# A change to a kernel

A Trainium2 kernel in Tile for eight cores. Each change is traced through the code before it is run; then its result is given, and at the end why.

## The inputs

From the reference program:

~~~python
D_MODEL = 2048
BATCH = 1
SEQ = 256
DEPTH = 1
CTX_LEN = 256
GRID_W = 64
SSM_EXPAND = 2
D_INNER = SSM_EXPAND * D_MODEL
SSM_HEAD_DIM = 64
SSM_HEADS = D_INNER // SSM_HEAD_DIM
SSM_GROUPS = 8
HEADS_PER_GROUP = SSM_HEADS // SSM_GROUPS
SSM_STATE = 128
SSM_CONV = 5
CHUNK = 128
CONV_DIM = D_INNER + 2 * SSM_GROUPS * SSM_STATE
D_CF = D_MODEL
CF_KERNEL = 31
D_FF = -(-8 * D_MODEL // (3 * 256)) * 256
EPS = 1e-6
OFF_Z = D_INNER
OFF_XBC = OFF_Z + CONV_DIM
OFF_DT = OFF_XBC + 2 * SSM_HEADS
OFF_GLU = OFF_DT + 2 * D_CF
D_IN_TOTAL = OFF_GLU + 2 * D_MODEL
kernel_name = "hybrid_ssd_conformer_dit_block"
_first_inputs = setup_float32
_narrow_inputs = setup_float32
~~~

The reference program's inputs, by name, type and shape, before any split over the cores:

~~~text
x: bfloat16 [1, 256, 2048]
c: bfloat16 [1, 2048]
ctx: bfloat16 [1, 256, 2048]
c_ctx: bfloat16 [2048]
w_mod: bfloat16 [1, 2048, 12288]
b_mod: bfloat16 [1, 12288]
norm_mix: bfloat16 [1, 2048]
w_in: bfloat16 [1, 2048, 18560]
ssm_conv_w: bfloat16 [1, 5, 6144]
ssm_conv_b: bfloat16 [1, 6144]
dt_bias: bfloat16 [1, 2, 64]
a_log: bfloat16 [1, 2, 64]
d_skip: bfloat16 [1, 64]
ssm_norm: bfloat16 [1, 4096]
cf_conv_w: bfloat16 [1, 31, 2048]
cf_conv_b: bfloat16 [1, 2048]
cf_ln_g: bfloat16 [1, 2048]
cf_ln_b: bfloat16 [1, 2048]
w_proj_a: bfloat16 [1, 4096, 2048]
w_proj_b: bfloat16 [1, 2048, 2048]
w_out: bfloat16 [1, 2048, 2048]
norm_ffn: bfloat16 [1, 2048]
w_ffn_gate: bfloat16 [1, 2048, 5632]
w_ffn_up: bfloat16 [1, 2048, 5632]
w_ffn_down: bfloat16 [1, 5632, 2048]
norm_final: bfloat16 [2048]
~~~

## The kernel

This version passes the check below. Parts that the changes do not touch are left out, as marked.

~~~python
from concourse import mybir, bass
import contextlib
AX = ("core_a", "core_b", "hbm")
def input_shard_spec():
    col = (None, None, AX)
    return {
        "ctx": (None, AX, None), "w_proj_a": col, "w_proj_b": col, "w_out": col,
        "w_ffn_gate": col, "w_ffn_up": col, "w_ffn_down": col,
        "ssm_norm": (None, AX), "d_skip": (None, AX),
        "dt_bias": col, "a_log": col, "cf_conv_w": col,
        "cf_conv_b": (None, AX), "cf_ln_g": (None, AX), "cf_ln_b": (None, AX),
        "norm_ffn": (None, AX), "norm_final": (AX,),
    }
def kernel(tc, ins, outs):
    nc = tc.nc
    bf = mybir.dt.bfloat16
    f32 = mybir.dt.float32
    A = mybir.AluOpType
    F = mybir.ActivationFunctionType
    X = mybir.AxisListType.X
    G = [list(range(8))]
    ds = bass.ds
    V, S, PE, GP, SP = nc.vector, nc.scalar, nc.tensor, nc.gpsimd, nc.sync
    EPS = 1e-6
    with contextlib.ExitStack() as es:
# ... lines 26 to 28 left out
        psum = es.enter_context(tc.psum_pool(name="ps", bufs=1))
        E = mybir.EngineType
        es.enter_context(tc.manual_schedule(engines={E.PE, E.DVE, E.Activation, E.Pool, E.SP}))
        def big(name):
            return psum.tile([128, 512], f32, name=name, tag="big", bufs=6)
        def small(shape, dt, name):
            return psum.tile(shape, dt, name=name, tag="small", bufs=2)
        def wt(shape, name):
            return wpool.tile(shape, bf, name=name, tag="w", bufs=8)
        def at_(shape, dt, name, tag, bufs):
            return apool.tile(shape, dt, name=name, tag=tag, bufs=bufs)
        def L8(shape, name, dt=bf):
            return at_(shape, dt, name, "L8", 5)
        def J4(shape, name, dt=bf):
            return at_(shape, dt, name, "J4", 4)
        def T2(shape, name, dt=f32):
            return at_(shape, dt, name, "T2", 4)
        def T1(shape, name, dt=f32):
            return at_(shape, dt, name, "T1", 6)
        def ct(shape, dt, name):
            return cpool.tile(shape, dt, name=name)
        class Exchange:
            count = 0
            def __init__(self, *every):
                Exchange.count += 1
                self.every = list(every)
                self.block = tc.collective(replica_groups=G, shared_outs=self.every, sems=len(every), stream="s%d" % (Exchange.count % 4))
                self.cc = self.block.__enter__()
                self.n = 0
            def send(self, mine):
                cc, e, sem = self.cc, self.every[self.n], self.cc.sems[self.n]
                inc = cc.remote_dma_broadcast_einops(e, mine, remote_sem=sem, repeat="R p f -> S p R f")
                cc.wait_inc(sem, inc, acquire=[e])
                self.n += 1
                if self.n == len(self.every):
                    self.block.__exit__(None, None, None)
        def fl(ap):
            return ap.rearrange("p a b -> p (a b)")
        mall = ct([128, 8, 8], f32, "mall")
        hce, hxe = wt([128, 2, 8, 256], "hce"), wt([128, 8, 512], "hxe")
        xmod = Exchange(hce[:, 0], mall[:], hce[:, 1], hxe[:])
# ... lines 70 to 72 left out
        def ld1(out, in_):
            n = len(hist)
            if n > 11 and n % 2 == 0:
                SP.dma_start(out=dummy[:, n // 2 % 16:n // 2 % 16 + 1], in_=hist[n - DEPTH])
            SP.dma_start(out=out, in_=in_)
            hist.append(out[0:1, 0:1, 0:4])
        def ld(out, in_):
            n = out.shape[1]
            if n < 2:
                ld1(out, in_)
                return
            ld1(out[:, 0:n // 2], in_[:, 0:n // 2])
            ld1(out[:, n // 2:n], in_[:, n // 2:n])
        pr2 = ct([52, 128], bf, "pr2")
        alg = ct([128, 16], bf, "alg")
        S.dma_start(out=pr2[0:16], in_=ins["c"][0].rearrange("(k p) -> k p", p=128))
        S.dma_start(out=pr2[16:32], in_=ins["c_ctx"][:].rearrange("(k p) -> k p", p=128))
        S.dma_start(out=pr2[32:48], in_=ins["norm_mix"][0].rearrange("(k p) -> k p", p=128))
        S.dma_start(out=pr2[48:52], in_=ins["ssm_norm"][0].rearrange("(k p) -> k p", p=128))
        x_v = ins["x"][0].rearrange("(t p) d -> p t d", p=128)
        raw = J4([64, 2048], "raw")
        SP.dma_start(out=raw[0:32], in_=ins["ctx"][0])
        pid = nc.sync.partition_id()
        SP.dma_start(out=raw[32:64], in_=ins["x"][0, ds(pid * 32, 32), :])
        w_mod = ins["w_mod"][0].rearrange("(k p) (s c) -> p k s c", p=128, s=6)
        wm0 = [wt([128, 16, 256], "wm0%d" % s) for s in range(2)]
        def ldm(s, q):
            ld1(wm0[s][:, 8 * q:8 * q + 8], w_mod[:, 8 * q:8 * q + 8, s, ds(pid * 256, 256)])
# ... lines 101 to 103 left out
        SP.dma_start(out=pbm[:], in_=ins["b_mod"][0].rearrange("(s d) -> s d", s=6)[:, ds(pid * 256, 256)])
        ldm(1, 1)
        cw = ct([6, 768], bf, "cw")
        dtb = ct([128, 16], bf, "dtb")
        dsk = ct([128, 8], bf, "dsk")
# ... lines 109 to 112 left out
        w_in = ins["w_in"][0].rearrange("(k p) c -> p k c", p=128)
        wxs = [wt([128, 8, 512], "wxs%d" % q) for q in range(2)]
        ident = ct([128, 128], bf, "ident")
        V.memset(ident[:], 0.0)
        GP.affine_select(out=ident[:], in_=ident[:], compare_op=A.not_equal, fill=1.0, base=0, pattern=[[-1, 128]], channel_multiplier=1)
        ones = ct([128, 128], bf, "ones")
        V.memset(ones[:], 1.0)
        onesf = ct([128, 128], f32, "onesf")
        V.memset(onesf[:], 1.0)
        identf = ct([128, 128], f32, "identf")
        mhalf = ct([128, 4], f32, "mhalf")
        V.memset(mhalf[:], -0.5)
        V.tensor_copy(identf[:], ident[:])
# ... lines 126 to 129 left out
        for (o, n, src) in ((0, 512, pidg * 512), (512, 128, 4096 + pidg * 128), (640, 128, 5120 + pidg * 128)):
            GP.dma_start(out=cw[0:5, o:o + n], in_=ins["ssm_conv_w"][0, :, ds(src, n)])
            GP.dma_start(out=cw[5:6, o:o + n], in_=ins["ssm_conv_b"][:, ds(src, n)])
        def tri(name, mult, step, op):
            t = ct([128, 128], bf, name)
# ... lines 135 to 142 stand in the diff
                PE.matmul(pw[:], ones[:], ones[:], start=True, stop=True)
        sc = ct([128, 16, 2], bf, "sc")
        pt2p = small([128, 52], bf, "pt2p")
        pt2 = ct([128, 52], f32, "pt2")
        PE.transpose(pt2p[:], pr2[:], ident[0:52, 0:52])
        V.tensor_copy(pt2[:], pt2p[:])
        S.activation(sc[:].rearrange("p k v -> p v k"), pt2[:, 0:32].rearrange("p (v k) -> p v k", v=2), F.Silu)
        mps = small([128, 2, 2, 2], f32, "mps")
        def mod_mm(s):
            for j in range(2):
                for k in range(16):
                    PE.matmul(mps[:, s, j], wm0[s][:, k, j * 128:(j + 1) * 128], sc[:, k],
                              start=(s == 1 and j == 0 and k == 0), stop=(s == 0 and j == 1 and k == 15))
        ss = ct([64, 2], f32, "ss")
        rr = ct([64, 1], f32, "rr")
        junk = J4([64, 2048], "junk")
# ... lines 159 to 170 stand in the diff
        xmod.send(fl(hsh[0][:, 0:8]))
        V.tensor_copy(hsh[1][:], tp[:, :, 32:64])
        mod_mm(1)
        pbmp = small([128, 2, 6], bf, "pbmp")
        for j in range(2):
            PE.transpose(pbmp[:, j], pbm[:, j * 128:(j + 1) * 128], ident[0:6, 0:6])
        mod_mm(0)
        pct = ct([128, 2, 18], f32, "pct")
        V.tensor_copy(pct[:, :, 11:17], pbmp[:])
# ... lines 180 to 186 stand in the diff
        LE = tri("LE", -1, 1, A.is_ge)
        GE = tri("GE", 1, -1, A.is_ge)
        GT = tri("GT", 1, -1, A.is_gt)
        LT = tri("LT", -1, 1, A.is_gt)
        GP.dma_start(out=dtb[:], in_=ins["dt_bias"][0].rearrange("a b -> (a b)").partition_broadcast(128))
# ... lines 192 to 201 stand in the diff
        wbc = wt([128, 16, 256], "wbc")
        for q in range(2):
            ld(wbc[:, 8 * q:8 * q + 8, 0:128], w_in[:, 8 * q:8 * q + 8, ds(8192 + pid * 128, 128)])
        wdt = ct([128, 16, 16], bf, "wdt")
        ld(wdt[:, :, 0:8], w_in[:, :, ds(10240 + pid * 8, 8)])
        ld(wdt[:, :, 8:16], w_in[:, :, ds(10304 + pid * 8, 8)])
        for q in range(2):
            ld(wbc[:, 8 * q:8 * q + 8, 128:256], w_in[:, 8 * q:8 * q + 8, ds(9216 + pid * 128, 128)])
        def load8(name, specs):
            r = []
            for q in range(2):
                w = wt([128, 8, 512], name + str(q))
                o = 0
                for (off, n) in specs:
                    if n == 512:
                        for hh in range(2):
                            ld(w[:, 4 * hh:4 * hh + 4], w_in[:, q * 8 + 4 * hh:q * 8 + 4 * hh + 4, ds(off, n)])
                    else:
                        ld(w[:, :, o:o + n], w_in[:, q * 8:q * 8 + 8, ds(off, n)])
                    o += n
                r.append(w)
            return r
        def loadk(name, src, nk=16):
            w = wt([128, nk, 256], name)
            h = nk // 2
            for q in range(2):
                ld(w[:, q * h:q * h + h], src[:, q * h:q * h + h])
            return w
        wgl = load8("wgl", [(10368 + pid * 256, 256), (12416 + pid * 256, 256)])
        xres = ct([128, 2, 256], bf, "xres")
        ld(xres[:], x_v[:, :, ds(pid * 256, 256)])
        wm = [loadk("wm%d" % s, w_mod[:, :, s, ds(pid * 256, 256)]) for s in (2, 3, 4, 5)]
        wz = load8("wz", [(pid * 512, 512)])
        wga = load8("wga", [(14464 + pid * 256, 256), (16512 + pid * 256, 256)])
        wpb = loadk("wpb", ins["w_proj_b"][0].rearrange("(k p) c -> p k c", p=128))
        pa_v = ins["w_proj_a"][0].rearrange("(k p) c -> p k c", p=128)
        wpa = [loadk("wpa%d" % q, pa_v[:, q * 16:q * 16 + 16]) for q in range(2)]
        wo = loadk("wo", ins["w_out"][0].rearrange("(k p) c -> p k c", p=128))
# ... lines 240 to 244 left out
            for q, v_ in enumerate((gv, uv)):
                wgu[p, q] = wt([128, 16, n], "wgu%d%d" % (p, q))
                for h in range(2):
                    ld(wgu[p, q][:, 8 * h:8 * h + 8], v_[:, 8 * h:8 * h + 8, 256 * p:256 * p + n])
        load_ffn(0)
# ... lines 250 to 264 stand in the diff
                                   pt2[:, 32:48].rearrange("p (r j) -> p r j", j=2), A.add, A.mult)
        def modulate(out, src, k, v, eng):
            a_, b_ = Ac[:, v, k:k + 1], mav[:, k // 2, 0, k % 2, v:v + 1]
            if eng is V:
                V.tensor_scalar(out, src, a_, b_, A.mult, A.add)
            else:
                S.activation(out, src, F.Identity, scale=a_, bias=b_)
        hTc, hTx = L8([128, 16, 256], "hTc"), L8([128, 16, 256], "hTx")
        def modulate_all(h, e, v):
            for k in range(16):
                modulate(h[:, k].rearrange("p (r t) -> p r t", r=8), e(k), k, v, V if k % 3 < 2 else S)
# ... lines 276 to 283 stand in the diff
        fdiag = ct([128, 2, 7, 128], bf, "fdiag")
        xbcT = L8([128, 6, 512], "xbcT")
        xtok = [at_([128, 2, 512], bf, "xtok%d" % s, "X2", 2) for s in range(2)]
        btok = ct([128, 4, 128], bf, "btok")
        def project_xs(s, hT):
            ps = [big("pxs") for _ in range(2)]
            for k in range(16):
                for i in range(4):
                    PE.matmul(ps[i // 2][:, (i % 2) * 256:(i % 2) * 256 + 256], wxs[k // 8][:, k % 8, i * 128:(i + 1) * 128], hT[:, k],
                              start=(k == 0 and i % 2 == 0), stop=(k == 15 and i % 2 == 1))
            for q in range(2):
                S.copy(pad[:, 2 * q:2 * q + 2, s, 2:258], ps[q][:].rearrange("p (i t) -> p i t", i=2))
        def project_bc(s, hT):
            n = 1 if s == 0 else 2
            pb = big("pb")
            for i in range(n):
                for k in range(16):
                    PE.matmul(pb[:, i * 256:i * 256 + 256], wbc[:, k, i * 128:(i + 1) * 128], hT[:, k], start=(k == 0), stop=(k == 15))
            S.copy(pad[:, 4:4 + n, s, 2:258], pb[:, 0:n * 256].rearrange("p (i t) -> p i t", i=n))
        pdt = small([128, 4, 16], f32, "pdt")
        def project_dt(s, hT):
# ... lines 305 to 328 stand in the diff
                PE.transpose(bp[:, c], xbcT[:, 4, (2 * s + c) * 128:(2 * s + c + 1) * 128], ident[:])
            xp = [psum.tile([128, 4, 128], bf, name="xp", tag="big", bufs=6) for _ in range(2)]
            for c in range(2):
                for i in range(4):
                    PE.transpose(xp[c][:, i], xbcT[:, i, (2 * s + c) * 128:(2 * s + c + 1) * 128], ident[:])
            S.copy(xtok[s][:, 0].rearrange("p (i n) -> p i n", i=4), xp[0][:])
            V.tensor_copy(btok[:, 2 * s:2 * s + 2], bp[:])
            V.tensor_copy(xtok[s][:, 1].rearrange("p (i n) -> p i n", i=4), xp[1][:])
        project_xs(0, hTc)
        pcfp = small([128, 2, 12], bf, "pcfp")
        for j in range(2):
# ... lines 340 to 346 stand in the diff
        dtr = ct([128, 4, 16], f32, "dtr")
        V.tensor_tensor(dtr[:], pdt[:], dtb[:].unsqueeze(1).to_broadcast([128, 4, 16]), A.add)
        dtt = ct([128, 4, 16], f32, "dtt")
        S.activation(dtt[:], dtr[:], F.Softplus)
        dab = ct([128, 4, 16], bf, "dab")
        V.scalar_tensor_tensor(dab[:], dtt[:], -1.0, an[:].unsqueeze(1).to_broadcast([128, 4, 16]), A.mult, A.mult)
        project_bc(0, hTc)
        rdas = {}
        for c, d in ((0, 0), (0, 1), (1, 0), (1, 1)):
            trim = LE if d == 0 else GE
            rda = T2([128, 8, 128], "rda", bf)
            (V if d == 0 else GP).tensor_tensor(
                rda[:], trim[:].unsqueeze(1).to_broadcast([128, 8, 128]),
                dab[:, 2 + c, d * 8:d * 8 + 8].unsqueeze(2).to_broadcast([128, 8, 128]), A.mult)
            rdas[c, d] = rda
# ... lines 362 to 368 stand in the diff
                PE.matmul(psm[:, slot], m[:], dab[:, c, d * 8:d * 8 + 8], start=(n == 0), stop=(n == len(terms) - 1))
        dsum(0, [(GT, 0, 0), (ones, 1, 0)])
        dsum(1, [(GT, 1, 0)])
        dsum(2, [(LT, 0, 1)])
# ... lines 373 to 382 left out
        S.activation(ex[:], psm[:], F.Exp)
        fac = ct([128, 6, 8], f32, "fac")
        V.tensor_tensor(fac[:, 0:2], ex[:, 0:2], dtt[:, 0:2, 0:8], A.mult)
        V.tensor_tensor(fac[:, 2:4], ex[:, 2:4], dtt[:, 0:2, 8:16], A.mult)
        V.tensor_tensor(fac[:, 4], ex[:, 4], dtt[:, 2, 0:8], A.mult)
        V.tensor_tensor(fac[:, 5], ex[:, 5], dtt[:, 3, 8:16], A.mult)
        def scaled(name, c, f, eng):
            t = at_([128, 8, 64], bf, name, "K1", 10)
            eng.tensor_tensor(t[:], xtok[c // 2][:, c % 2].rearrange("p (h n) -> p h n", h=8), f.unsqueeze(2).to_broadcast([128, 8, 64]), A.mult)
            return t
        Ms = {}
        def decay(c, d):
            seg = GT if d == 0 else LT
            M = at_([128, 8, 128], bf, "M%d%d" % (c, d), "M2", 4)
            for q in range(2):
                pseg = big("pseg")
                PE.matmul(pseg[:], seg[:], fl(rdas[c, d][:, 4 * q:4 * q + 4]), start=True, stop=True)
                S.activation(fl(M[:, 4 * q:4 * q + 4]), pseg[:], F.Exp)
            Ms[c, d] = M
        project_bc(1, hTx)
        decay(0, 0)
# ... lines 404 to 412 stand in the diff
            for (p_, b) in ((pv, 256), (pu, 0)):
                for k in range(16):
                    PE.matmul(p_[:, 0:256], wgl[k // 8][:, k % 8, b + j * 128:b + (j + 1) * 128], hTx[:, k], start=(k == 0), stop=(k == 15))
            th = T1([128, 256], "th")
# ... lines 417 to 442 stand in the diff
            PE.matmul(pcb[:, c], xbcT[:, 4, tk], xbcT[:, 5, tk], start=True, stop=True)
        cbms = {}
        for c in range(2):
# ... lines 446 to 462 stand in the diff
        V.scalar_tensor_tensor(a2[:], mo[:, 2], 1.0, pct[:, :, 10], A.add, A.mult)
        def masks(c):
            for d in range(2):
                cbm = cbms[c, d]
                M = Ms[c, d]
                V.tensor_tensor(M[:], M[:], cbm[:].unsqueeze(1).to_broadcast([128, 8, 128]), A.mult)
        def y_off(c):
            r = []
            tk = slice(256 + c * 128, 256 + (c + 1) * 128)
            for d in range(2):
                po = big("po")
                PE.matmul(po[:], xbcT[:, 5, tk], fl(st[c, d][:]), start=True, stop=True)
                yo = at_([128, 8, 64], bf, "yo", "yo", 4)
                V.tensor_tensor(yo[:], po[:].rearrange("p (h n) -> p h n", h=8),
                                ex[:, 6 + 2 * d + c].unsqueeze(2).to_broadcast([128, 8, 64]), A.mult)
                r.append(yo)
            return r
        def y_chunk(c, yos):
            py = big("py")
            PE.matmul(py[:], ident[:], fl(dx[c][:]), start=True, stop=False)
            for d in range(2):
                for h in range(8):
                    PE.matmul(py[:, h * 64:(h + 1) * 64], Ms[c, d][:, h], xd[c, d][:, h], start=False, stop=False)
                PE.matmul(py[:], ident[:], fl(yos[d][:]), start=False, stop=(d == 1))
            return py
        sz = ct([128, 2, 512], bf, "sz")
        def z_chunk(c):
            pz = big("pz")
            for k in range(16):
                PE.matmul(pz[:], hTx[:, k, c * 128:(c + 1) * 128], wz[k // 8][:, k % 8], start=(k == 0), stop=(k == 15))
            S.activation(sz[:, c], pz[:], F.Silu)
        gss = ct([128, 2], f32, "gss")
        def g_chunk(c, py):
            g = T1([128, 512], "g", bf)
            V.tensor_tensor(g[:], py[:], sz[:, c], A.mult)
            junk2 = T1([128, 512], "junk2", bf)
            S.activation(junk2[:], g[:], F.Square, accum_out=gss[:, c:c + 1])
            return g
        def g_T(c, g):
            gp = small([128, 4, 128], bf, "gp")
            for i in range(4):
                PE.transpose(gp[:, i], g[:, i * 128:(i + 1) * 128], ident[:])
            gT = ct([128, 514], bf, "gT%d" % c)
            V.tensor_tensor(gT[:, 0:512].rearrange("p (i t) -> p i t", i=4), gp[:], pt2[:, 48:52].unsqueeze(2).to_broadcast([128, 4, 128]), A.mult)
            V.tensor_copy(gT[:, 512:513], gss[:, c:c + 1])
            V.tensor_tensor(gT[:, 513:514], gss[:, c:c + 1], gT[:, 512:513], A.subtract)
            return gT
        cv = J4([128, 2, 2, 256], "cv", f32)
        pcv = big("pcv")
# ... lines 512 to 517 left out
        for j in range(2):
            o = pcv[:, j * 256:(j + 1) * 256]
            V.tensor_scalar(cv[:, 0, j], o, pct[:, j, 7:8], None, A.add)
            S.activation(cv[:, 1, j], o, F.Square, bias=pct[:, j, 7:8])
# ... lines 522 to 525 left out
        pst = small([128, 2, 2], f32, "pstat")
        for c in range(2):
            for q in range(2):
                for j in range(2):
                    PE.matmul(pst[:, c, q:q + 1], cv[:, q, j, c * 128:(c + 1) * 128], onesf[:, 0:1], start=(j == 0), stop=(j == 1))
        lst = ct([128, 4], f32, "lst")
        S.copy(lst[:], fl(pst[:]))
        xln.send(lst[:])
        ge = [L8([128, 8, 514], "ge0")]
        cfe = L8([128, 8, 2, 256], "cfe")
        ge.append(L8([128, 8, 514], "ge1"))
        xg = Exchange(cfe[:].rearrange("p r j t -> p r (j t)"), ge[0][:], ge[1][:])
        z_chunk(1)
        dx.append(scaled("dx1", 3, dsk[:], V))
        xd[1, 0] = scaled("xd10", 3, dtt[:, 3, 0:8], V)
        xd[1, 1] = scaled("xd11", 3, dtt[:, 3, 8:16], V)
        masks(1)
        tg = at_([128, 4, 256], bf, "tg", "X2", 2)
        pgs = {}
        def gates(q, i):
            if i == 0:
                pgs[q] = big("pg")
# ... lines 548 to 550 left out
            if i == 1:
                S.activation(fl(tg[:, 2 * q:2 * q + 2]), pg[:], F.Tanh, scale=0.5)
        lsum = ct([128, 4], f32, "lsum")
        V.tensor_reduce(lsum[:], lall[:].rearrange("p r c -> p c r"), X, A.add)
# ... lines 555 to 559 left out
        V.scalar_tensor_tensor(mr[:, 1], lv[:, :, 1], 1.0 / 2048, m2[:], A.mult, A.subtract)
        V.tensor_scalar(mr[:, 1], mr[:, 1], 0.0, EPS, A.max, A.add)
        GP.tensor_tensor(mr[:, 1], mr[:, 1], mhalf[:, 0:2], A.pow)
        pln = big("pln")
        for q in range(2):
            for cc_ in range(2):
                dg = T1([128, 128], "dg")
                V.tensor_scalar(dg[:], identf[:], mr[:, q, cc_:cc_ + 1], None, A.mult)
                PE.matmul(pln[:, (2 * q + cc_) * 128:(2 * q + cc_ + 1) * 128], onesf[:], dg[:], start=True, stop=True)
        py0 = y_chunk(0, yos0)
        cfT = ct([128, 2, 256], bf, "cfT")
        V.tensor_tensor(cv[:, 0], cv[:, 0], pln[:, 0:256].unsqueeze(1).to_broadcast([128, 2, 256]), A.subtract)
        V.tensor_tensor(cv[:, 0], cv[:, 0], pln[:, 256:512].unsqueeze(1).to_broadcast([128, 2, 256]), A.mult)
        for j in range(2):
            S.activation(cfT[:, j], cv[:, 0, j], F.Silu, scale=pct[:, j, 8:9], bias=pct[:, j, 9:10])
        xg.send(fl(cfT[:]))
# ... lines 576 to 578 left out
        xg.send(gT0[:])
        gates(1, 1)
        py1 = y_chunk(1, yos1)
        g1 = g_chunk(1, py1)
        gates(0, 0)
# ... lines 584 to 592 stand in the diff
                PE.transpose(pxr[:, j, c * 128:(c + 1) * 128], xres[:, c, j * 128:(j + 1) * 128], ident[:])
        xrT = ct([128, 2, 256], bf, "xrT")
        V.tensor_copy(xrT[:], pxr[:])
        gb = ct([128, 256], f32, "gb")
        g2d = []
        for j in range(2):
            dg = at_([128, 128], f32, "g2d", "g2d", 2)
            V.tensor_scalar(dg[:], identf[:], mo[:, 3, j:j + 1], None, A.mult)
            g2d.append(dg)
        def g2_rows():
            pgb = small([128, 256], f32, "pgb")
            for j in range(2):
                PE.matmul(pgb[:, j * 128:(j + 1) * 128], onesf[:], g2d[j][:], start=True, stop=True)
            S.copy(gb[:], pgb[:])
        def row_scale(cols, n, name):
            r = ct([128, 1], f32, name)
# ... lines 609 to 615 stand in the diff
            pyb = big("pyb")
            for j in range(2):
                for k in range(16):
# ... lines 619 to 674 stand in the diff
        def x1_tokens(c):
            px1 = small([128, 256], f32, "px1")
            for j in range(2):
                PE.transpose(px1[:, j * 128:(j + 1) * 128], x1T[c][:, j], identf[:])
            S.copy(x1[:, c], px1[:])
        x1_tokens(0)
        fbias = ct([128, 6, 2], f32, "fbias")
        wtl = [at_([128, 8, 128], bf, "wtl%d" % i, "M2", 4) for i in range(2)]
        rbs = [ct([128, 128], f32, "rb%d" % c) for c in range(2)]
# ... lines 684 to 694 stand in the diff
            PE.matmul(prb[:], onesf[:], dg[:], start=True, stop=True)
            S.copy(rbs[c][:], prb[:])
        pgus = {}
        def ffn_mm(c, ft, between=None):
            w_ = 129 if c == 0 else 128
            pgu = big("pgu")
            for q in range(2 if ft < 5 else 1):
                for k in range(16):
                    lhs = wgu[ft // 2, q][:, k, ft % 2 * 128:ft % 2 * 128 + 128] if ft < 5 else wtl[k // 8][:, k % 8]
                    PE.matmul(pgu[:, q * 256:q * 256 + w_], lhs, hev[c][:, k // 2, (k % 2) * 129:(k % 2) * 129 + w_], start=(k == 0), stop=(k == 15))
# ... lines 705 to 707 left out
        def ffn_act(c, ft):
            rb = rbs[c]
            pv = pgus[c, ft][:].rearrange("p (q t) -> p q t", q=2)
            if ft < 5:
                if c == 0:
                    V.tensor_copy(fbias[:, ft], pv[:, :, 128])
                sg_ = T1([128, 2, 128], "sg_")
                V.tensor_tensor(sg_[:], pv[:, :, 0:128], rb[:].unsqueeze(1).to_broadcast([128, 2, 128]), A.mult)
                sl = T1([128, 128], "sl")
                S.activation(sl[:], sg_[:, 0], F.Silu, bias=fbias[:, ft, 0:1])
                V.scalar_tensor_tensor(at[c][:, ft], sg_[:, 1], fbias[:, ft, 1:2], sl[:], A.add, A.mult)
            else:
                if c == 0:
                    V.tensor_copy(fbias[:, 5, 0:1], pv[:, 0, 128:129])
                sg_ = T1([128, 128], "sg5")
                V.tensor_tensor(sg_[:], pv[:, 0, 0:128], rb[:], A.mult)
                sl = T1([64, 128], "sl5")
                S.activation(sl[:], sg_[0:64], F.Silu, bias=fbias[0:64, 5, 0:1])
                up = T1([64, 128], "up5")
                V.tensor_scalar(up[:], sg_[64:128], fbias[64:128, 5, 0:1], None, A.add)
                V.tensor_tensor(at[c][0:64, 5], up[:], sl[:], A.mult)
            if ft == 3:
                xa.send(at[c][:, 0:4].rearrange("p i t -> p (i t)"))
            if ft == 5:
                xa.send(at[c][:, 4:6].rearrange("p i t -> p (i t)"))
        row_sum(0)
# ... lines 734 to 740 stand in the diff
            w = wt([128, 2, 8, 256], "wdn%d" % j)
            for i in range(2):
                b = (2 * j + i) * 128
                m = min(128, 704 - b)
                ld(w[0:m, i], dn_v[b:b + m])
            wdn.append(w)
        ae = []
        for c in range(2):
            ae.append((L8([128, 8, 4, 128], "ae0%d" % c), J4([128, 8, 2, 128], "ae1%d" % c)))
# ... lines 750 to 753 left out
        xa = Exchange(*[t[:].rearrange("p r i t -> p r (i t)") for c in range(2) for t in ae[c]])
# ... lines 755 to 769 left out
        x1_tokens(1)
        for ft in range(1, 6):
            ffn_act(1, ft - 1)
            ffn_mm(1, ft)
# ... lines 774 to 784 stand in the diff
            c, o, w = halves[n]
            pd = big("pd")
            for ft in range(6):
                m = 128 if ft < 5 else 64
                for r in range(8):
                    l_ = ae[c][0][:, r, ft] if ft < 4 else ae[c][1][0:m, r, ft - 4]
                    PE.matmul(pd[:, 0:w], l_, wdn[ft // 2][0:m, ft % 2, r, o:o + w], start=(ft == 0 and r == 0), stop=(ft == 5 and r == 7))
            e = slice(o, o + w)
            V.tensor_tensor(x2[c][:, e], pd[:, 0:w], gb[:, e], A.mult)
            V.tensor_tensor(x2[c][:, e], x2[c][:, e], x1[:, c, e], A.add)
# ... lines 795 to 818 stand in the diff
        finish(0)
# ... lines 820 to 823 stand in the diff
~~~

## The check

Each version is built for the chip and then run in the instruction-level simulator with its race detector on. The run must end, and the outputs must be finite and agree with the reference within bounds. A version can fail by a data race, a semaphore race, a deadlock, NaN or inf, wrong values, a read of memory that it has not written, or a refusal by the build. The simulator fills memory that was never written with NaN and refuses most reads of bytes that still belong to an earlier tile. Tile gives a tile its slot at its first write; tiles of one tag take their slots in the order in which the code first writes them, while other ready work may be reordered; a deadlock over slots is found when the kernel is built.

## Change 1, to the kernel above

~~~diff
--- before.py
+++ after.py
@@ -135,8 +135,7 @@
             GP.affine_select(out=t[:], in_=ones[:], compare_op=op, fill=0.0, base=0, pattern=[[step, 128]], channel_multiplier=mult)
             return t
         def rsqrt(out, ssum, n):
-            V.tensor_scalar(out, ssum, 1.0 / n, EPS, A.mult, A.add)
-            GP.tensor_tensor(out, out, mhalf[:, 0:out.shape[1]], A.pow)
+            GP.tensor_scalar(out, ssum, n * EPS, -0.5, A.add, A.pow)
         def warm(n):
             pw = small([128, 128], f32, "pw")
             for _ in range(n):
@@ -159,12 +158,11 @@
         V.scalar_tensor_tensor(junk[:, 0:1152], raw[:, 0:1152], 1.0, raw[:, 0:1152], A.mult, A.mult, accum_out=ss[:, 0:1])
         S.activation(junk[:, 1152:2048], raw[:, 1152:2048], F.Square, accum_out=ss[:, 1:2])
         V.tensor_tensor(rr[:], ss[:, 0:1], ss[:, 1:2], A.add)
-        V.tensor_scalar(rr[:], rr[:], 1.0 / 2048, EPS, A.mult, A.add)
-        GP.tensor_tensor(rr[:], rr[:], mhalf[0:64, 0:1], A.pow)
+        rsqrt(rr[:], rr[:], 2048)
         hsh = [T2([128, 16, 32], "hsh%d" % s, bf) for s in range(2)]
         tp = psum.tile([128, 16, 64], bf, name="tp", tag="big", bufs=6)
         for q in range(2):
-            V.tensor_scalar(raw[:, q * 1024:(q + 1) * 1024], raw[:, q * 1024:(q + 1) * 1024], rr[:], None, A.mult)
+            V.tensor_scalar(raw[:, q * 1024:(q + 1) * 1024], raw[:, q * 1024:(q + 1) * 1024], rr[:], 2048 ** 0.5, A.mult, A.mult)
             for k in range(8 * q, 8 * q + 8):
                 PE.transpose(tp[:, k], raw[:, k * 128:(k + 1) * 128], ident[0:64, 0:64])
         V.tensor_copy(hsh[0][:], tp[:, :, 0:32])
@@ -180,7 +178,11 @@
         V.tensor_tensor(msrc[:], mps[:], pct[:, :, 11:13].rearrange("p j s -> p s j").unsqueeze(3).to_broadcast([128, 2, 2, 2]), A.add)
         xmod.send(msrc[:].rearrange("p s j v -> p (s j v)"))
         xmod.send(fl(hsh[0][:, 8:16]))
-        warm(28)
+        cwt = ct([128, 6, 6], f32, "cwt")
+        cwp = small([128, 6, 6], bf, "cwp")
+        for i in range(6):
+            PE.transpose(cwp[:, i], cw[:, i * 128:(i + 1) * 128], ident[0:6, 0:6])
+        warm(26)
         GP.dma_start(out=pcf[0:7], in_=ins["cf_conv_w"][0, 12:19, :])
         for i, nm in enumerate(("cf_conv_b", "cf_ln_g", "cf_ln_b", "norm_ffn")):
             GP.dma_start(out=pcf[7 + i:8 + i], in_=ins[nm][:, :])
@@ -192,10 +194,10 @@
         GP.dma_start(out=alg[:], in_=ins["a_log"][0].rearrange("a b -> (a b)").partition_broadcast(128))
         GP.dma_start(out=dsk[:], in_=ins["d_skip"][0].partition_broadcast(128))
         GP.dma_start(out=nfin[:], in_=ins["norm_final"][:].partition_broadcast(128))
-        ld1(wxs[0][:, 0:2], w_in[:, 0:2, ds(4096 + pid * 512, 512)])
+        for k in (0, 2):
+            ld1(wxs[0][:, k:k + 2], w_in[:, k:k + 2, ds(4096 + pid * 512, 512)])
         hold = ct([1, 8], f32, "hold")
         SP.dma_start(out=hold[:], in_=msrc[0:1].rearrange("p s j v -> p (s j v)"))
-        ld1(wxs[0][:, 2:4], w_in[:, 2:4, ds(4096 + pid * 512, 512)])
         for q in range(2):
             for hh in range(1 - q, 2):
                 ld(wxs[q][:, 4 * hh:4 * hh + 4], w_in[:, 8 * q + 4 * hh:8 * q + 4 * hh + 4, ds(4096 + pid * 512, 512)])
@@ -250,15 +252,11 @@
         load_ffn(1)
         lall = ct([128, 8, 4], f32, "lall")
         mav = mall[:].rearrange("p r (s j v) -> p r s j v", s=2, j=2)
-        cwt = ct([128, 6, 6], f32, "cwt")
-        cwp = small([128, 6, 6], bf, "cwp")
-        for i in range(6):
-            PE.transpose(cwp[:, i], cw[:, i * 128:(i + 1) * 128], ident[0:6, 0:6])
-        V.tensor_copy(cwt[:], cwp[:])
-        cdiag = L8([128, 6, 5, 128], "cdiag")
+        cdiag = ct([128, 2, 5, 128], bf, "cdiag")
         pad = L8([128, 6, 2, 260], "pad")
         V.memset(pad[:, :, :, 0:2], 0.0)
         V.memset(pad[:, :, :, 258:260], 0.0)
+        V.tensor_copy(cwt[:], cwp[:])
         Ac = ct([128, 2, 16], f32, "Ac")
         for v in (1, 0):
             V.scalar_tensor_tensor(Ac[:, v].rearrange("p (r j) -> p r j", j=2), mav[:, :, 1, :, v], 1.0,
@@ -276,8 +274,8 @@
         modulate_all(hTc, lambda k: hce[:, k // 8, :, (k % 8) * 32:(k % 8) * 32 + 32], 1)
         an = ct([128, 16], f32, "an")
         S.activation(an[:], alg[:], F.Exp)
-        for n in range(30):
-            GP.tensor_scalar(cdiag[:, n // 5, n % 5], ident[:], cwt[:, n // 5, n % 5:n % 5 + 1], None, A.mult)
+        for n in range(10):
+            GP.tensor_scalar(cdiag[:, n // 5, n % 5], ident[:], cwt[:, 4 + n // 5, n % 5:n % 5 + 1], None, A.mult)
             if n == 3:
                 xmod.send(fl(hsh[1][:]))
         xln = Exchange(lall[:])
@@ -305,24 +303,25 @@
             for c in range(2):
                 for k in range(16):
                     PE.matmul(pdt[:, 2 * s + c], hT[:, k, c * 128:(c + 1) * 128], wdt[:, k], start=(s == 0 and c == 0 and k == 0), stop=(s == 1 and c == 1 and k == 15))
-        def conv(s):
-            sl = slice(s * 256, s * 256 + 256)
-            for i0 in (0, 2, 4):
-                pc = big("pc")
-                for i in range(i0, i0 + 2):
-                    o = pc[:, (i - i0) * 256:(i - i0) * 256 + 256]
-                    for k in range(5):
-                        PE.matmul(o, cdiag[:, i, k], pad[:, i, s, k:k + 256], start=(k == 0), stop=(k == 4))
-                for i in range(i0, i0 + 2):
-                    S.activation(xbcT[:, i, sl], pc[:, (i - i0) * 256:(i - i0) * 256 + 256], F.Silu, bias=cwt[:, i, 5:6])
+        def conv_bc():
+            pc = big("pc")
+            for i in (4, 5):
+                o = pc[:, (i - 4) * 256:(i - 4) * 256 + 256]
+                for k in range(5):
+                    PE.matmul(o, cdiag[:, i - 4, k], pad[:, i, 1, k:k + 256], start=(k == 0), stop=(k == 4))
+            for i in (4, 5):
+                S.activation(xbcT[:, i, 256:512], pc[:, (i - 4) * 256:(i - 4) * 256 + 256], F.Silu, bias=cwt[:, i, 5:6])
         acc = {}
-        def conv_ctx(*tiles):
+        def conv(s, tiles):
             for i in tiles:
-                acc[i] = T1([128, 256], "acc")
-                V.tensor_scalar(acc[i][:], pad[:, i, 0, 0:256], cwt[:, i, 0:1], None, A.mult)
+                acc[s, i] = T1([128, 256], "acc") if s == 0 else at_([128, 256], f32, "acc1", "K1", 10)
+                V.tensor_scalar(acc[s, i][:], pad[:, i, s, 0:256], cwt[:, i, 0:1], None, A.mult)
             for k in range(1, 5):
                 for i in tiles:
-                    V.scalar_tensor_tensor(acc[i][:], pad[:, i, 0, k:k + 256], cwt[:, i, k:k + 1], acc[i][:], A.mult, A.add)
+                    V.scalar_tensor_tensor(acc[s, i][:], pad[:, i, s, k:k + 256], cwt[:, i, k:k + 1], acc[s, i][:], A.mult, A.add)
+        def conv_silu(s, n):
+            for i in range(n):
+                S.activation(xbcT[:, i, s * 256:s * 256 + 256], acc[s, i][:], F.Silu, bias=cwt[:, i, 5:6])
         def to_tokens(s):
             bp = small([128, 2, 128], bf, "bp")
             for c in range(2):
@@ -340,7 +339,7 @@
             PE.transpose(pcfp[:, j, 0:11], pcf[:, j * 128:(j + 1) * 128], ident[0:11, 0:11])
         V.tensor_copy(pct[:, :, 0:11], pcfp[:, :, 0:11])
         modulate_all(hTx, lambda k: hxe[:, :, k * 32:(k + 1) * 32], 0)
-        conv_ctx(0, 1, 2)
+        conv(0, (0, 1, 2))
         project_xs(1, hTx)
         project_dt(0, hTc)
         project_dt(1, hTx)
@@ -362,7 +361,7 @@
         for j in range(2):
             for k in range(7):
                 GP.tensor_scalar(fdiag[:, j, k], ident[:], pct[:, j, k:k + 1], 0.5, A.mult, A.mult)
-        conv_ctx(3, 4)
+        conv(0, (3, 4))
         psm = small([128, 12, 8], f32, "psm")
         def dsum(slot, terms):
             for n, (m, c, d) in enumerate(terms):
@@ -404,9 +403,10 @@
         decay(0, 1)
         decay(1, 0)
         decay(1, 1)
-        for i in range(5):
-            S.activation(xbcT[:, i, 0:256], acc[i][:], F.Silu, bias=cwt[:, i, 5:6])
-        conv(1)
+        conv(1, (0, 1))
+        conv(1, (2, 3))
+        conv_silu(0, 5)
+        conv_bc()
         glu = ct([128, 2, 256], bf, "glu")
         def glu_half(j):
             pv, pu = big("pv"), big("pu")
@@ -417,26 +417,26 @@
             S.activation(th[:], pv[:, 0:256], F.Tanh, scale=0.5)
             V.scalar_tensor_tensor(glu[:, j], th[:], 1.0, pu[:, 0:256], A.add, A.mult)
         glu_half(0)
+        conv_silu(1, 4)
         to_tokens(0)
         xw = [scaled("xw%d" % s, c, fac[:, s], (V if s % 2 == 0 else GP)) for s, c in enumerate((0, 1, 0, 1))]
+        glu_half(1)
         to_tokens(1)
-        glu_half(1)
+        xw += [scaled("xw%d" % s, c, fac[:, s], V) for s, c in ((4, 2), (5, 3))]
+        xd, dx = {}, []
+        dx.append(scaled("dx0", 2, dsk[:], GP))
+        xd[0, 1] = scaled("xd01", 2, dtt[:, 2, 8:16], GP)
         st, decs = {}, {}
         for d in range(2):
             ps = big("pst")
             PE.matmul(ps[:], btok[:, 0], fl(xw[2 * d][:]), start=True, stop=False)
             PE.matmul(ps[:], btok[:, 1], fl(xw[2 * d + 1][:]), start=False, stop=True)
             s0 = ct([128, 8, 64], bf, "s0%d" % d)
-            V.tensor_copy(fl(s0[:]), ps[:])
+            S.copy(fl(s0[:]), ps[:])
             st[d, d] = s0
             dec = T2([128, 8, 64], "dec")
             V.tensor_tensor(dec[:], ps[:].rearrange("p (h n) -> p h n", h=8), ex[:, 10 + d].unsqueeze(2).to_broadcast([128, 8, 64]), A.mult)
             decs[d] = dec
-        xw += [scaled("xw%d" % s, c, fac[:, s], V) for s, c in ((4, 2), (5, 3))]
-        xd, dx = {}, []
-        dx.append(scaled("dx0", 2, dsk[:], GP))
-        xd[0, 0] = scaled("xd00", 2, dtt[:, 2, 0:8], V)
-        xd[0, 1] = scaled("xd01", 2, dtt[:, 2, 8:16], GP)
         pcb = small([128, 2, 128], f32, "pcb")
         for c in range(2):
             tk = slice(256 + c * 128, 256 + (c + 1) * 128)
@@ -446,17 +446,18 @@
             for d in range(2):
                 cbms[c, d] = at_([128, 128], bf, "cbm", "cbm", 4)
                 V.tensor_tensor(cbms[c, d][:], pcb[:, c], (LE if d == 0 else GE)[:], A.mult)
+        pm = small([128, 4, 2], f32, "pm")
+        for s in range(4):
+            for j in range(2):
+                for k in range(16):
+                    PE.matmul(pm[:, s, j:j + 1], wm[s][:, k, j * 128:(j + 1) * 128], sc[:, k, 0:1], start=(k == 0), stop=(k == 15))
         for d in range(2):
             ps2 = big("pst2")
             PE.matmul(ps2[:], btok[:, 2 + d], fl(xw[4 + d][:]), start=True, stop=True)
             s1 = ct([128, 8, 64], bf, "s1%d" % d)
             V.tensor_tensor(fl(s1[:]), ps2[:], fl(decs[d][:]), A.add)
             st[1 - d, d] = s1
-        pm = small([128, 4, 2], f32, "pm")
-        for s in range(4):
-            for j in range(2):
-                for k in range(16):
-                    PE.matmul(pm[:, s, j:j + 1], wm[s][:, k, j * 128:(j + 1) * 128], sc[:, k, 0:1], start=(k == 0), stop=(k == 15))
+        xd[0, 0] = scaled("xd00", 2, dtt[:, 2, 0:8], V)
         mo = ct([128, 4, 2], f32, "mo")
         V.tensor_tensor(mo[:], pm[:], pct[:, :, 13:17].rearrange("p j s -> p s j"), A.add)
         a2 = ct([128, 2], f32, "a2")
@@ -584,9 +585,10 @@
         gT1 = g_T(1, g1)
         gates(0, 1)
         xg.send(gT1[:])
-        mev = [J4([128, 8, 2, 128], "mev%d" % c) for c in range(2)]
-        hev = [J4([128, 8, 260], "hev%d" % c) for c in range(2)]
-        xm = Exchange(*[m[:].rearrange("p r j t -> p r (j t)") for m in mev], *[h[:] for h in hev])
+        mev = [J4([128, 2, 8, 128], "mev%d" % c) for c in range(2)]
+        hev = [J4([128, 8, 258], "hev%d" % c) for c in range(2)]
+        sev = [ct([128, 8, 1], f32, "sev%d" % c) for c in range(2)]
+        xm = Exchange(mev[0][:].rearrange("p j r t -> p r j t"), mev[1][:, 0], mev[1][:, 1], hev[0][:], sev[0][:], hev[1][:], sev[1][:])
         pxr = small([128, 2, 256], bf, "pxr")
         for j in range(2):
             for c in range(2):
@@ -609,7 +611,7 @@
             V.tensor_reduce(r[:], cols, mybir.AxisListType.XY, A.add)
             rsqrt(r[:], r[:], n)
             dg = T1([128, 128], "dg")
-            V.tensor_scalar(dg[:], identf[:], r[:], None, A.mult)
+            V.tensor_scalar(dg[:], identf[:], r[:], n ** 0.5, A.mult, A.mult)
             return dg
         def proj(c):
             tk = slice(c * 128, (c + 1) * 128)
@@ -619,56 +621,62 @@
                     PE.matmul(pyb[:, j * 128:(j + 1) * 128], wpb[:, k, j * 128:(j + 1) * 128], cfe[:, k // 2, k % 2, tk], start=(k == 0), stop=(k == 15))
             dg = row_scale(ge[c][:, :, 512:514], 4096, "rg%d" % c)
             prg = small([128, 128], f32, "prg")
-            pya = big("pya")
-            for k in range(32):
-                PE.matmul(pya[:, 0:128], wpa[k // 16][:, k % 16, 0:128], ge[c][:, k // 4, (k % 4) * 128:(k % 4) * 128 + 128], start=(k == 0), stop=(k == 31))
-            PE.matmul(prg[:], onesf[:], dg[:], start=True, stop=True)
+            mb = T1([128, 2, 128], "mb")
             tga = T1([128, 2, 128], "tga")
             rgs = T1([128, 128], "rgs")
-            S.copy(rgs[:], prg[:])
-            V.scalar_tensor_tensor(tga[:], tg[:, 0:2, tk], 1.0, rgs[:].unsqueeze(1).to_broadcast([128, 2, 128]), A.add, A.mult)
-            mb = T1([128, 2, 128], "mb")
             V.scalar_tensor_tensor(mb[:], tg[:, 2:4, tk], 1.0, pyb[:, 0:256].rearrange("p (j t) -> p j t", j=2), A.add, A.mult)
-            for j in (1,):
+            mT = ct([128, 2, 128], bf, "mT%d" % c)
+            for j in range(2):
+                pya = big("pya")
                 for k in range(32):
-                    PE.matmul(pya[:, j * 128:(j + 1) * 128], wpa[k // 16][:, k % 16, j * 128:(j + 1) * 128], ge[c][:, k // 4, (k % 4) * 128:(k % 4) * 128 + 128], start=(k == 0), stop=(k == 31))
-            ma = T1([128, 2, 128], "ma")
-            V.tensor_tensor(fl(ma[:]), pya[:, 0:256], fl(tga[:]), A.mult)
-            mT = ct([128, 2, 128], bf, "mT%d" % c)
-            V.tensor_tensor(mT[:], ma[:], mb[:], A.add)
-            xm.send(fl(mT[:]))
+                    PE.matmul(pya[:, 0:128], wpa[k // 16][:, k % 16, j * 128:(j + 1) * 128], ge[c][:, k // 4, (k % 4) * 128:(k % 4) * 128 + 128], start=(k == 0), stop=(k == 31))
+                    if j == 0 and k == 15:
+                        PE.matmul(prg[:], onesf[:], dg[:], start=True, stop=True)
+                        S.copy(rgs[:], prg[:])
+                        V.scalar_tensor_tensor(tga[:], tg[:, 0:2, tk], 1.0, rgs[:].unsqueeze(1).to_broadcast([128, 2, 128]), A.add, A.mult)
+                ma = T1([128, 128], "ma")
+                V.tensor_tensor(ma[:], pya[:, 0:128], tga[:, j], A.mult)
+                V.tensor_tensor(mT[:, j], ma[:], mb[:, j], A.add)
+                if c == 1:
+                    xm.send(mT[:, j])
+            if c == 0:
+                xm.send(mT[:])
         for c in range(2):
             proj(c)
         g1h = ct([128, 2], f32, "g1h")
         V.tensor_scalar(g1h[:], mo[:, 0], 0.5, None, A.mult)
         x1T = [ct([128, 2, 128], f32, "x1T%d" % c) for c in range(2)]
-        hpay = [ct([128, 260], bf, "hpay%d" % c) for c in range(2)]
+        hpay = [ct([128, 258], bf, "hpay%d" % c) for c in range(2)]
+        hst = [ct([128, 1], f32, "hst%d" % c) for c in range(2)]
+        for c in range(2):
+            V.tensor_copy(hpay[c][:].rearrange("p (j t) -> p j t", j=2)[:, :, 128], mo[:, 1])
         sqs = {}
         def w_out(c):
             tk = slice(c * 128, (c + 1) * 128)
             po = big("pout")
-            for j in range(2):
-                for k in range(16):
-                    PE.matmul(po[:, j * 128:(j + 1) * 128], wo[:, k, j * 128:(j + 1) * 128], mev[c][:, k // 2, k % 2], start=(k == 0), stop=(k == 15))
+            for h in range(2):
+                for j in range(2):
+                    for q in range(8):
+                        PE.matmul(po[:, j * 128:(j + 1) * 128], wo[:, 2 * q + h, j * 128:(j + 1) * 128], mev[c][:, h, q],
+                                  start=(h == 0 and j == 0 and q == 0), stop=(h == 1 and j == 1 and q == 7))
             for j in range(2):
                 V.scalar_tensor_tensor(x1T[c][:, j], po[:, j * 128:(j + 1) * 128], g1h[:, j:j + 1], xrT[:, j, tk], A.mult, A.add)
             sqs[c] = T1([128, 2, 128], "sq")
             S.activation(sqs[c][:], x1T[c][:], F.Square)
             for j in range(2):
                 V.tensor_scalar(hpay[c][:, j * 129:j * 129 + 128], x1T[c][:, j], a2[:, j:j + 1], None, A.mult)
-            V.tensor_copy(hpay[c][:, 0:258].rearrange("p (j t) -> p j t", j=2)[:, :, 128], mo[:, 1])
+            xm.send(hpay[c][:])
         def w_stat(c):
             pxs_ = small([128, 1], f32, "pxss")
             for j in range(2):
                 PE.matmul(pxs_[:], sqs[c][:, j], onesf[:, 0:1], start=(j == 0), stop=(j == 1))
-            V.tensor_copy(hpay[c][:, 258:259], pxs_[:])
-            V.tensor_tensor(hpay[c][:, 259:260], pxs_[:], hpay[c][:, 258:259], A.subtract)
-            xm.send(hpay[c][:])
+            V.tensor_copy(hst[c][:], pxs_[:])
+            xm.send(hst[c][:])
         w_out(0)
         g2_rows()
         w_stat(0)
         hold1 = ct([1, 8], bf, "hold1")
-        SP.dma_start(out=hold1[:], in_=hpay[0][0:1, 252:260])
+        SP.dma_start(out=hold1[:], in_=hpay[0][0:1, 250:258])
         load_ffn(2)
         w_out(1)
         x1 = at_([128, 2, 256], f32, "x1", "M2", 4)
@@ -684,11 +692,11 @@
         rx = [ct([128, 1], f32, "rx%d" % c) for c in range(2)]
         rdg = {}
         def row_sum(c):
-            V.tensor_reduce(rx[c][:], hev[c][:, :, 258:260], mybir.AxisListType.XY, A.add)
+            V.tensor_reduce(rx[c][:], sev[c][:, :, 0], X, A.add)
             rsqrt(rx[c][:], rx[c][:], 2048)
         def row_diag(c):
             rdg[c] = T1([128, 128], "dg")
-            V.tensor_scalar(rdg[c][:], identf[:], rx[c][:], None, A.mult)
+            V.tensor_scalar(rdg[c][:], identf[:], rx[c][:], 2048 ** 0.5, A.mult, A.mult)
         def rows(c):
             dg = rdg[c]
             prb = small([128, 128], f32, "prb")
@@ -734,7 +742,7 @@
         ffn_mm(0, 0, lambda: w_stat(1))
         row_diag(0)
         hold2 = ct([1, 8], bf, "hold2")
-        SP.dma_start(out=hold2[:], in_=hpay[1][0:1, 252:260])
+        SP.dma_start(out=hold2[:], in_=hpay[1][0:1, 250:258])
         dn_v = ins["w_ffn_down"][0].rearrange("(r k) c -> k r c", r=8)
         wdn = []
         for j in range(3):
@@ -774,11 +782,12 @@
         ffn_act(1, 5)
         out_v = outs[0][0].rearrange("(t p) d -> p t d", p=128)
         halves = [(0, 0, 256), (1, 0, 128), (1, 128, 128)]
-        xe = [J4([128, 8, 258], "x2a0"), J4([128, 8, 2, 130], "x2a1")]
-        xf = Exchange(xe[0][:], xe[1][:, :, 0, 0:128], xe[1][:, :, 1])
+        xe = [J4([128, 8, 256], "x2a%d" % c) for c in range(2)]
+        xs = [ct([128, 8, c + 1], f32, "xs%d" % c) for c in range(2)]
+        xf = Exchange(xe[0][:], xs[0][:], xe[1][:, :, 0:128], xe[1][:, :, 128:256], xs[1][:])
         x2 = [T1([128, 256], "x2") for c in range(2)]
         fss = ct([128, 4], f32, "fss")
-        pay = [ct([128, 258], bf, "pay%d" % c) for c in range(2)]
+        pay = [ct([128, 256], bf, "pay%d" % c) for c in range(2)]
         rf = [ct([128, 1], f32, "rf%d" % c) for c in range(2)]
         fin = [J4([128, 2048], "fin") for c in range(2)]
         def down(n):
@@ -795,24 +804,20 @@
             junk4 = T1([128, 256], "junk4", bf)
             S.activation(junk4[:, e], x2[c][:, e], F.Square, accum_out=fss[:, n:n + 1])
             V.tensor_tensor(pay[c][:, e], x2[c][:, e], nfin[:, e], A.mult)
+            xf.send(pay[c][:, e])
             if n != 1:
-                if n == 2:
-                    V.tensor_tensor(fss[:, 2:3], fss[:, 1:2], fss[:, 2:3], A.add)
-                V.tensor_copy(pay[c][:, 256:257], fss[:, n:n + 1])
-                V.tensor_tensor(pay[c][:, 257:258], fss[:, n:n + 1], pay[c][:, 256:257], A.subtract)
-            xf.send(pay[c][:] if n == 0 else pay[c][:, 0:128] if n == 1 else pay[c][:, 128:258])
+                xf.send(fss[:, 0:1] if n == 0 else fss[:, 1:3])
         def finish(c):
-            st_ = xe[0][:, :, 256:258] if c == 0 else xe[1][:, :, 1, 128:130]
-            V.tensor_reduce(rf[c][:], st_, mybir.AxisListType.XY, A.add)
+            V.tensor_reduce(rf[c][:], xs[c][:], mybir.AxisListType.XY, A.add)
             rsqrt(rf[c][:], rf[c][:], 2048)
         def store(c):
+            src = xe[c][:].rearrange("p r n -> p (r n)")
+            for (o, n, e) in ((0, 1024, V), (1024, 512, V), (1536, 512, S)) if c == 1 else ((0, 1024, V), (1024, 1024, V)):
+                if e is V:
+                    V.tensor_scalar(fin[c][:, o:o + n], src[:, o:o + n], rf[c][:], 2048 ** 0.5, A.mult, A.mult)
+                else:
+                    S.activation(fin[c][:, o:o + n], src[:, o:o + n], F.Copy, scale=rfs[:])
             for q in range(2):
-                f = fin[c][:, q * 1024:(q + 1) * 1024].rearrange("p (r h n) -> p r h n", r=4, h=2)
-                if c == 0:
-                    src = xe[0][:, 4 * q:4 * q + 4, 0:256].rearrange("p r (h n) -> p r h n", h=2)
-                else:
-                    src = xe[1][:, 4 * q:4 * q + 4, :, 0:128]
-                V.tensor_scalar(f, src, rf[c][:], None, A.mult)
                 (SP if q == 0 else S).dma_start(out=out_v[:, c, q * 1024:(q + 1) * 1024], in_=fin[c][:, q * 1024:(q + 1) * 1024])
         down(0)
         down(1)
@@ -820,4 +825,6 @@
         down(2)
         store(0)
         finish(1)
+        rfs = ct([128, 1], f32, "rfs")
+        GP.tensor_scalar(rfs[:], rf[1][:], 2048 ** 0.5, None, A.mult)
         store(1)
~~~

### Trace

**Step 1. The hunks, in order.**
- `rsqrt` becomes one GP instruction with `n * EPS` and `-0.5`, and every user multiplies by `n ** 0.5`.
- The `rr` path uses `rsqrt`, and `raw` is scaled by `rr` and `2048 ** 0.5`.
- `cwt`/`cwp` (tag small) and six transposes move ahead of `warm(26)`.
- The `wxs[0]` loads 0:2 and 2:4 both precede `hold`.
- `cdiag` leaves L8 for cpool and shrinks to `[128, 2, 5, 128]`. The `cwt` copy moves after the `pad` memsets.
- The `cdiag` loop drops from 30 to 10 trips, with `cwt` index `4 + n // 5`.
- `conv(s)` splits into `conv_bc` (PE), `conv` (V, acc in T1 or K1) and `conv_silu` (S).
- Calls move: `glu_half(1)`, the xw/dx/xd scalings, the `s0` copy to S, and `pm` before `pst2`.
- `mev` becomes `[128, 2, 8, 128]`, `hev` has 258 columns, `sev` is new, and `xm` has seven parts.
- `proj`, `w_out` and `w_stat` are reshaped; `hpay` has 258 columns; `hst` is new.
- `row_sum`/`row_diag` and the hold slices follow.
- `xe`, `xs`, `xf` (five parts), `pay`, `finish`, `store` and `rfs` change.

**Step 2. The algebra of `rsqrt`.** `GP.tensor_scalar(out, ssum, n * EPS, -0.5, A.add, A.pow)` gives (s + n·eps)^-0.5, which equals n^-0.5·(s/n + eps)^-0.5. Is the missing factor restored everywhere?
- `raw`: `2048 ** 0.5`.
- `row_scale`: `n ** 0.5` = 64 for 4096.
- `row_diag`: `2048 ** 0.5`.
- `store`: the V pieces carry it, and the S piece takes it through `rfs`.

All five uses are covered. The GP inputs `rr`, `r`, `rx`, `rf` are SBUF tiles, so the Trainium skill's rule in "PSUM — Partial Sum Buffer" that GpSimd cannot touch PSUM is kept.

**Step 3. `cwp` in the small tag, two slots.** First writes run `pt2p`, `mps`, `pbmp`, `cwp`, `pw`, `pcfp`, `pdt`. Could `cwp` starve? `pt2p` is read by the `pt2` copy. `mps` is read by `msrc` and `pbmp` by `pct`, both issued before the new transposes. `cwp` and `pw` then hold the two slots. `pw` has no reader. `cwp` is freed by `V.tensor_copy(cwt[:], cwp[:])`, which waits only on the transposes. `pcfp` and `pdt` come later. The `cw` DMAs were issued on GP earlier, so PE waits on nothing behind it.

**Step 4. `cdiag` and the conv indices.** n=0 writes `cdiag[:,0,0]` from `cwt[:,4,0]`; n=5 writes `[1,0]` from tile 5; n=9 writes `[1,4]`. `xmod.send` at n==3 remains inside ten trips. `conv_bc` reads `cdiag[:, i - 4, k]` for i=4,5 and writes `xbcT[:, 4:6, 256:512]`.
Coverage of `xbcT`: `conv_silu(0, 5)` fills tiles 0–4 of 0:256, and `conv_silu(1, 4)` fills tiles 0–3 of 256:512. `xbcT[:,5,0:256]` has no printed reader: `pcb` and `po` use columns from 256 up. `conv_silu(1, 4)` stands before both `to_tokens` calls.

**Step 5. Tag K1, ten slots.** First writes: acc1 ×4 (1–4), xw0–3 (5–8), xw4, xw5 (9, 10), dx0 (11), xd01 (12), xd00 (13), dx1 (14), xd10 (15), xd11 (16). Numbers 11–14 need the acc1 slots, last read in `conv_silu(1, 4)` on S, which waits only on V's conv. Numbers 15 and 16 take xw0 and xw1, read by the `pst` matmuls. No cycle appears. Both kinds of tile are 1024 bytes. In T1, five ctx accs plus the first `th` make six; the second `th` reuses an acc whose Silu precedes it on S.

**Step 6. L8 with one tile fewer.** Order: `pad`, `hTc`, `hTx`, `xbcT`, `ge0` (fresh fifth), then `cfe` and `ge1` on earlier slots whose readers are done or ahead in program order. cpool grows by 2560 bytes plus small tiles; the total cannot be formed because the pool lines are left out.

**Step 7. `s0` on S.** S copies `ps` while V computes `dec` from the same bank. "PSUM — Partial Sum Buffer" counts two reading engines as a collision; the kernel is under Tile, which serializes same-bank pairs of engines. `pm` before `pst2` leaves the small order bp, bp, pcb, pm unchanged.

**Step 8. The `xm` parts against the sends.** Parts: mev0, mev1[:,0], mev1[:,1], hev0, sev0, hev1, sev1. Sends: `proj(0)` one, `proj(1)` two, `w_out(0)`, `w_stat(0)`, `w_out(1)`, then `w_stat(1)` inside `ffn_mm(0, 0, ...)`. That is seven, in matching order. J4 first writes stay mev0, mev1, hev0, hev1.

One shape stands out: `xm.send(mT[:])` passes `[128, 2, 128]` into `[128, 8, 2, 128]` under `repeat="R p f -> S p R f"`, while every other send has two dims. The axis order p, R, rest is right. A strict three-name pattern would refuse four dims. The printed lines do not show how that call treats extra trailing dims, so this stays open as a possible build refusal.

**Step 9. `w_out` and `proj`.** Old k = 2r + j; the new code uses `wo[:, 2 * q + h]` with `mev[c][:, h, q]`, which is the same pairing. `start` is set once, at h=j=q=0. The j=1 columns then find clear bits and overwrite, and later trips add, as the Trainium skill's "PSUM — Partial Sum Buffer" describes for disjoint columns. In `proj`, `prg` sits inside the `pya` chain at k=15 but in another tile, so another bank. V waits on `rgs`, S on `prg`, PE on `dg`, and `dg` precedes on V. T1 takes dg, mb, rgs, tga, ma, ma: six.

**Step 10. Payloads.** `hpay` columns 128 and 257 are filled by the early copy of `mo[:, 1]`, and the rest in `w_out`, before its send. `hold1` reads 250:258, in bounds. `sev[c][:, :, 0]` is `[128, 8]`, reduced along X.

**Step 11. The tail.** `xf` parts: xe0, xs0, xe1 low, xe1 high, xs1. `down(0)` sends two, `down(1)` one, `down(2)` two with `fss[:, 1:3]` into `[128, 8, 2]`. The total matches five. `src` flattens r then n, giving column r·256+n. `store(0)` takes only V, so `rfs` is unread there; `rfs` is written before `store(1)`. ACTIVATE's scale may be a per-partition pointer, as "ScalarE: Activation LUTs" states.

**Step 12. Weighing.** Scale factors, slot orders, send counts and indices agree. The riskiest new access is the four-dim `mev[0]` part. Its layout is closed by `mev[c][:, h, q]`, but its acceptance by the unchanged pattern is not visible; a refusal there would be met first, at build. The forecast is a pass, with H as the main alternative.

Verdict before the run: it passes the check (chance of passing: 64 in 100).

### Result

The version was refused by the build.

~~~text
AssertionError: tensor_scalar on nc.gpsimd: op0=add and op1=pow must each be one of bypass, add, subtract, mult, max, min, is_equal, is_gt, is_ge, is_le, is_lt, the Pool engine's TENSOR_SCALAR op set (neuron-cc: NCC_IXCG966 "Instruction engine check failed (Pool)"; a bit-vector op pair is a Vector-engine-only form there, NCC_IBIR766). not_equal and the bit-vector ops run on nc.vector.tensor_scalar; divide, pow, mod and abs_max on neither engine's tensor_scalar
~~~

## Trying a fix

The message refuses one `tensor_scalar` on `nc.gpsimd` whose pair is op0=add and op1=pow. The Pool set it lists holds add but no pow, and the message adds that pow runs on neither engine's `tensor_scalar`, so a move to V would not help. The pair comes from the new `rsqrt` line, `GP.tensor_scalar(out, ssum, n * EPS, -0.5, A.add, A.pow)`. The replaced code took the power with `GP.tensor_tensor` and `mhalf`, a form that built. A repair can supply (s + n*EPS)^-0.5 through that form, leaving the users' `n ** 0.5` factors valid. All users call `rsqrt`, so its body is the one place. Because `rr` has 64 partitions, the `mhalf` slice must follow `out.shape[0]`. The other printed GP `tensor_scalar` lines use only mult.

~~~diff
--- before.py
+++ after.py
@@ -136,5 +136,6 @@
             return t
         def rsqrt(out, ssum, n):
-            GP.tensor_scalar(out, ssum, n * EPS, -0.5, A.add, A.pow)
+            GP.tensor_scalar(out, ssum, n * EPS, None, A.add)
+            GP.tensor_tensor(out, out, mhalf[0:out.shape[0], 0:out.shape[1]], A.pow)
         def warm(n):
             pw = small([128, 128], f32, "pw")
~~~

Add alone is in the listed set, and the power returns to the `tensor_tensor` form that built before. Both instructions stay on GP and each core rereads its own partitions; `mhalf` covers 64 or 128 of them. No tile or slot is added. The first `rsqrt` call stands before `xm`, so the refusal may have hidden a second one: `xm.send(mT[:])` hands three dimensions to a pattern with names for two. That weighs heavily. Chance of passing: 50 in 100.

The patched version was refused by the build.

~~~text
AssertionError: LHS: pattern has rank + 2 data group(s) but the src AP is 3-D — the only difference between the AP shape and the pattern is the leading rank axis
~~~

### A second try, on top of the first

The first fault is gone: the build passed the `rsqrt` call on `rr` and met another that it had hidden. Step 8 left this one open. `xm.send(mT[:])` hands over `[128, 2, 128]`, the 3-D src AP of the message, while `R p f` has the rank and two data groups. The change caused it by sending `mT[:]` in place of `fl(mT[:])`; it also laid `mev[0]` out as `[128, 2, 8, 128]`, whose part has four dims and cannot merge j and t across r. With `R p f` kept, a repair has to supply a two-dim source, here with a three-dim destination. For c == 0 the two halves leave together, so r before j lets (j t) merge and keeps seven parts and seven sends; splitting would add an eighth of each. `w_out` must then read `mev[0][:, q, h]`. Every other printed send has two dims.

~~~diff
--- before.py
+++ after.py
@@ -587,8 +587,8 @@
         gates(0, 1)
         xg.send(gT1[:])
-        mev = [J4([128, 2, 8, 128], "mev%d" % c) for c in range(2)]
+        mev = [J4([128, 8, 2, 128], "mev0"), J4([128, 2, 8, 128], "mev1")]
         hev = [J4([128, 8, 258], "hev%d" % c) for c in range(2)]
         sev = [ct([128, 8, 1], f32, "sev%d" % c) for c in range(2)]
-        xm = Exchange(mev[0][:].rearrange("p j r t -> p r j t"), mev[1][:, 0], mev[1][:, 1], hev[0][:], sev[0][:], hev[1][:], sev[1][:])
+        xm = Exchange(mev[0][:].rearrange("p r j t -> p r (j t)"), mev[1][:, 0], mev[1][:, 1], hev[0][:], sev[0][:], hev[1][:], sev[1][:])
         pxr = small([128, 2, 256], bf, "pxr")
         for j in range(2):
@@ -642,5 +642,5 @@
                     xm.send(mT[:, j])
             if c == 0:
-                xm.send(mT[:])
+                xm.send(fl(mT[:]))
         for c in range(2):
             proj(c)
@@ -659,5 +659,5 @@
                 for j in range(2):
                     for q in range(8):
-                        PE.matmul(po[:, j * 128:(j + 1) * 128], wo[:, 2 * q + h, j * 128:(j + 1) * 128], mev[c][:, h, q],
+                        PE.matmul(po[:, j * 128:(j + 1) * 128], wo[:, 2 * q + h, j * 128:(j + 1) * 128], mev[0][:, q, h] if c == 0 else mev[1][:, h, q],
                                   start=(h == 0 and j == 0 and q == 0), stop=(h == 1 and j == 1 and q == 7))
             for j in range(2):
~~~

The first `xm` send becomes `[128, 256]` into `[128, 8, 256]`, the form the kernel had before the change, and `mev[0][:, q, h]` still meets `wo` row 2q + h. Bytes per tile, first-write order and the count of seven stay. What remains is what the two refusals hid: the one- or two-column payloads `hst` and `fss`, the `F.Copy` with `rfs` as scale, the pool totals behind left-out lines, and the slot order of the moved instructions. None shows a fault on paper. Chance of passing: 71 in 100.

The patched version passed the check.

The run confirms the patch, though not on a chip: power in `tensor_tensor` and a flattened `mT` both build, and the check passes. It cures both faults, adds no wait beyond the data's own, and gives up `rsqrt` as one instruction and the new layout of `mev[0]`. The add could equally stand on V. Whether the four-dim part alone would be refused was not run.

## Why change 1 failed

Two rules decide the case, both from the build's messages. An operation has to be in the set of the very instruction that carries it, on its engine. A broadcast's source must have exactly as many dims as its pattern names data groups, the leading rank axis not counted.

Before the change, -0.5 was read from `mhalf` by an instruction that takes the power, and `fl(mT[:])` merged j and t before the send.

On a chip. The build refuses this version, so no program exists and nothing reaches a chip.

The trace in hindsight. Step 2 went wrong. It quoted the failing line, proved the algebra, and then tested only that the operands lie in SBUF. It assumed that Pool's `tensor_scalar` accepts `A.pow`. The printed kernel gave a warning, not a proof: both removed Pool lines that took a power did so with `tensor_tensor` and a tile of -0.5 built for that purpose, and no printed `tensor_scalar` of the passing kernel used `pow`.

Step 8 left `xm.send(mT[:])` open as a possible refusal, and the second run bore it out once the first refusal was gone. Step 12 looked for the risk in the four-dim `mev[0]` part, but the message names the source. The patched version flattens both, so the part by itself stays untested. Step 12 still forecast a pass, with this risk as its main alternative.

Step 6 gave `ge0` the fresh fifth L8 slot by the order of the `tile()` calls. A slot is given at the first write, and `xg` names `cfe` before `ge[0]` and `ge[1]`, so `cfe` likely takes the fifth slot and `ge0` and `ge1` reuse earlier ones. Neither refusal turns on this.

To carry over. When a change folds two instructions into one, check each operation against that instruction's own set on its engine: `pow` passes in Pool's `tensor_tensor` but, by the message, is refused in `tensor_scalar` on both the Pool and the Vector engine. When it reshapes what a broadcast sends, count the source's dims against the data groups on the pattern's left side without the rank axis: `R p f` takes a source of two dims.
